# A change to a kernel

A Trainium2 kernel in raw Bass for eight cores. Each change is traced through the code before it is run; then its result is given, and at the end why.

## The inputs

From the reference program:

~~~python
D_MODEL = 1024
BATCH = 8
SEQ = 2048
DEPTH = 1
DEC_BATCH = 4
DEC_SEQ = 8192
PAST_LEN = 128
N_META = 16
GRID_W = 64
EXPAND = 2
D_MIX = EXPAND * D_MODEL
D_POOL = D_MIX // 2
D_NA = D_MIX - D_POOL
POOL_WINDOWS = (2, 4, 8, 16)
N_POOL_GROUPS = len(POOL_WINDOWS)
POOL_GROUP_W = D_POOL // N_POOL_GROUPS
NA_HEAD_DIM = 64
NA_HEADS = D_NA // NA_HEAD_DIM
NA_KR_MAX = 8
NA_KC = 16
RMS_EPS = 1e-6
D_IN = 2 * D_POOL + 4 * D_NA
kernel_name = "hymba_pool_natten_encoder"
def setup_inputs(seed: int = 0) -> dict:
    key = jax.random.key(seed)
    ks = jax.random.split(key, 12)
    f32 = jnp.float32
    return {
        "x_prompt": jax.random.normal(ks[0], (BATCH, SEQ, D_MODEL), f32),
        "x_sample": jax.random.normal(ks[1], (DEC_BATCH, DEC_SEQ, D_MODEL), f32),
        "meta_tokens": jax.random.normal(ks[2], (N_META, D_MODEL), f32),
        "norm_g": 1.0 + 0.02 * jax.random.normal(ks[3], (DEPTH, D_MODEL), f32),
        "w_in": jax.random.normal(ks[4], (DEPTH, D_MODEL, D_IN), f32) * D_MODEL ** -0.5,
        "w_pool": jax.random.normal(ks[5], (DEPTH, N_POOL_GROUPS, POOL_GROUP_W, POOL_GROUP_W), f32) * POOL_GROUP_W ** -0.5,
        "pool_scale": 1.0 + 0.02 * jax.random.normal(ks[6], (DEPTH, D_POOL), f32),
        "rpb": 0.02 * jax.random.normal(ks[7], (DEPTH, NA_HEADS, 2 * NA_KR_MAX - 1, 2 * NA_KC - 1), f32),
        "meta_bias": 0.02 * jax.random.normal(ks[8], (DEPTH, NA_HEADS, N_META), f32),
        "w_out": jax.random.normal(ks[9], (DEPTH, D_MIX, D_MODEL), f32) * D_MIX ** -0.5,
        "final_g": 1.0 + 0.02 * jax.random.normal(ks[10], (D_MODEL,), f32),
    }
~~~

## The kernel

This version passes the check below. Parts that the changes do not touch are left out, as marked.

~~~python
import re
import numpy as np
from contextlib import ExitStack
import concourse.bass as bass
import concourse.mybir as mybir
from concourse.bass_utils import run_bass_kernel_spmd
F32 = mybir.dt.float32
BF16 = mybir.dt.bfloat16
AF = mybir.ActivationFunctionType
ALU = mybir.AluOpType
NCORES = 8
D = 1024
KC = 8
# ... lines 14 to 17 left out
NMAIN = 48
NT = 51
NCH = 12
# ... lines 21 to 30 left out
class Op:
    __slots__ = ('eng', 'fn', 'deps', 'needed', 'val', 'is_dma', 'sem', 'idx', 'ent')
class Sched:
# ... lines 34 to 43 left out
        self.lastw = {}
        self.readers = {}
# ... lines 46 to 55 left out
    def heirs(self, r):
        n = self.owner(r)
        if n is None:
# ... lines 59 to 65 stand in the diff
        o.is_dma = dma is not None
        o.sem = None
        if o.is_dma:
            dma = (dma, eng == 'gpsimd')
# ... lines 70 to 74 left out
        def add(d):
            if d is None:
                return
            if (not d.is_dma) and (not o.is_dma) and d.eng == 'tensor' and eng == 'tensor':
                return
            k = id(d.sem) if d.is_dma else d.eng
            cur = deps.get(k)
            if cur is None or cur.idx < d.idx:
# ... lines 83 to 88 stand in the diff
                    add(self.lastw.get(q))
                    for d in self.readers.get(q, {}).values():
                        add(d)
# ... lines 92 to 94 left out
            add(self.lastw.get(r))
# ... lines 96 to 103 left out
        for r in reads:
            self.readers.setdefault(r, {})[(id(o.sem) if o.is_dma else eng)] = o
# ... lines 106 to 110 left out
    def flush(self):
# ... lines 112 to 117 left out
        final_dma = [(ent[0], ent[1]) for ent in self.dsem.values() if ent[1] > 0]
        with nc.Block(no_gpsimd_drain=True) as block:
            for e in ENGS:
                ops = self.q[e]
                def body(eng, ops=ops, e=e):
                    waited = {}
                    for o in ops:
                        for d, dv in o.deps:
                            sem = d.sem if d.is_dma else self.esem[d.eng]
                            val = dv if d.is_dma else d.val
                            if waited.get(id(sem), 0) >= val:
                                continue
                            eng.wait_ge(sem, val)
# ... lines 131 to 136 left out
                    if e == 'sync':
                        for sem, val in final_dma:
                            if waited.get(id(sem), 0) < val:
                                eng.wait_ge(sem, val)
                getattr(block, e)(body)
        self.reset()
def build_program():
    nc = bass.Bass('TRN2', target_bir_lowering=False)
    dt = lambda name, shape, dtype, kind: nc.dram_tensor(name, shape, dtype, kind=kind).ap()
    xall = dt('xall', [NT * 128, D], F32, 'ExternalInput')
# ... lines 147 to 151 left out
    fgb_d = dt('fgb', [128, D], F32, 'ExternalInput')
# ... lines 153 to 163 left out
    hT_d = dt('hT_s', [NCH, 128, KC, 512], BF16, 'Internal')
# ... lines 165 to 176 left out
    with ExitStack() as top:
        S = Sched(nc, top)
        bank2 = [top.enter_context(nc.psum_tensor('bankpair%d' % b, [128, 1024], F32)) for b in range(4)]
        banks = []
# ... lines 181 to 183 left out
        PS = lambda b: ('ps', b)
        sb = lambda es, name, shape, dtype: es.enter_context(nc.sbuf_tensor('sb_' + name, shape, dtype))
# ... lines 186 to 202 left out
        rec = sb(top, 'rec', [128, 8], F32)
# ... lines 204 to 208 left out
        held = [('Wq', W1, BF16), ('Wz', W1, BF16)] + [('FT%d' % i, [128, NH, 256], BF16) for i in range(4)]
# ... lines 210 to 212 left out
        first += [('Wp', [128, 8, 256], BF16), ('VH0', [128, VW], BF16), ('VH1', [128, VW], BF16), ('KMs', [128, KC, 128], BF16)]
        first += [('ctmp', [128, 128], F32), ('junk', [128, D], BF16), ('XN0', [128, D], BF16), ('XN1', [128, D], BF16)]
        first += [('HT0', H1, BF16), ('HT1', H1, BF16), ('KTs0', H1, BF16), ('KTs1', H1, BF16)]
# ... lines 216 to 222 stand in the diff
        second += [('Us%d' % i, [128, D], BF16) for i in range(2)] + [('PT%d' % i, [128, 4, 8, 128], BF16) for i in range(2)]
        second += [('KR2', [128, KC, 8, 64], BF16)] + [('VP1_%d' % q, [128, VW], BF16) for q in range(3)] + [('Us2', [128, D], BF16)]
        esz = {BF16: 2, F32: 4}
        nbytes = lambda shape, ty: int(np.prod(shape[1:])) * esz[ty]
        T = {}
# ... lines 228 to 253 left out
        at = lambda n, o=0: S.place[n][0] + o
# ... lines 255 to 275 left out
        Wq, Wz, XT = T['Wq'], T['Wz'], T['XT']
        FT, CT, XSG = several('FT', 4), several('CT', 2), several('XSG', 2)
        if True:
            Wg, Wo, UW = several('Wg', 8), several('Wo', 4), [[T['UW%d_%d' % (i, k)] for k in range(5)] for i in range(2)]
            HT3, AB, XR, TH, SG, Y, O = (several(n, k) for n, k in (('HT3_', 2), ('AB', 2), ('XR', 3), ('TH', 2), ('SG', 2), ('Y', 2), ('O', 2)))
            MIX, fgb, junk3 = T['MIX'], T['fgb'], T['junk3']
            def windows(N):
                out = []
                o = 0
                while o < N:
# ... lines 286 to 292 stand in the diff
            p3chunks = [(0, TA, 4 * c, 4) for c in range(4)] + [(TA, NMAIN - TA, 4 * c, 4) for c in range(4, NCH)]
            def p3_load(ci, q='sync'):
# ... lines 295 to 298 left out
                last = (t0 + nt == s0 + sn)
# ... lines 300 to 326 left out
            def p3_pooled(ci, cc, pb):
# ... lines 328 to 332 left out
                for k, (o, n) in enumerate(wins):
                    lastw = t0 + nt == s0 + sn and k == len(wins) - 1
# ... lines 335 to 338 left out
            def p3_gates(ci):
# ... lines 340 to 370 left out
                for fc in range(KC):
# ... lines 372 to 376 left out
                    ts = st3['tcount'] % 2; st3['tcount'] += 1
                    S.op('scalar', lambda e, ts=ts, pg=pg, N=N: e.activation(out=TH[ts][:, 0:N], in_=banks[pg][:, 0:N],
                                                                            func=AF.Tanh, scale=0.5),
                         reads=[PS(pg)], writes=[('TH', ts)])
                    S.op('vector', lambda e, ts=ts, pg=pg, N=N: e.scalar_tensor_tensor(
                        out=SG[ts][:, 0:N], in0=TH[ts][:, 0:N], scalar=1.0, in1=banks[pg][:, 0:N],
                        op0=ALU.add, op1=ALU.mult), reads=[('TH', ts), PS(pg)], writes=[('SG', ts)])
# ... lines 384 to 396 stand in the diff
                        for kc in range(16):
                            S.op('tensor', lambda e, po=po, kc=kc, cg=cg, j=j: e.matmul(
                                banks[po][:, :], MIX[:, kc, j * 128:(j + 1) * 128], Wo[kc // 4][:, kc % 4, cg * 512:(cg + 1) * 512],
                                start=(kc == 0), stop=(kc == 15)), reads=[('MIX', kc), ('Wo', kc // 4)], writes=[PS(po)])
# ... lines 401 to 406 stand in the diff
                    S.op('scalar', lambda e, ys=ys: e.activation(out=sd3[:, ys:ys + 1], in_=ssq3[:, ys:ys + 1], func=AF.Sqrt,
                                                                bias=epsb[:], scale=1.0 / D),
# ... lines 409 to 411 left out
                    S.op('vector', lambda e, ys=ys: e.scalar_tensor_tensor(
                        out=O[ys][:], in0=Y[ys][:], scalar=rs3[:, ys:ys + 1], in1=fgb[:], op0=ALU.mult, op1=ALU.mult),
# ... lines 414 to 424 left out
        if True:
            if True:
# ... lines 427 to 434 left out
                def p1_weight(i):
                    WS, W, c0 = T['WS%d' % i], (Wk if i < 4 else Wv), (3072 if i < 4 else 4096) + i % 4 * 256
                    S.op('sync', lambda e: e.dma_start(out=WS[:], in_=w_in_v[:, :, c0:c0 + 256]), writes=[('WS', i)], dma=('WS', i))
                def p1_wcast(i):
                    WS, W = T['WS%d' % i], (Wk if i < 4 else Wv)
                    evac('vector' if i % 2 else 'scalar', lambda: W[:, :, i % 4 * 256:i % 4 * 256 + 256], lambda: WS[:],
                         [('WS', i)], [('Wk' if i < 4 else 'Wv', i % 4)])
                def p1_consts():
                    S.op('gpsimd', lambda e: e.dma_start(out=bandw[:], in_=bandw_d), writes=['bandw'], dma='c7')
                    for i in range(2):
                        S.op('gpsimd', lambda e, i=i: e.dma_start(out=bande[i][:], in_=bande_d[i]), writes=[('bande', i)], dma=('c7', i))
                        S.op('gpsimd', lambda e, i=i: e.dma_start(out=inve[i][:], in_=inve_d[i]), writes=[('inve', i)], dma=('c8', i))
                    S.op('gpsimd', lambda e: e.dma_start(out=psc[:], in_=psT_d), writes=['psc'], dma='c6')
                    S.op('vector', lambda e: e.tensor_scalar(out=psc[:], in0=psc[:], scalar1=0.5, scalar2=None, op0=ALU.mult),
                         reads=['psc'], writes=['psc'])
                    S.op('gpsimd', lambda e: e.dma_start(out=mbP[:], in_=mbP_d), writes=['mbP'], dma='c9')
                    S.op('gpsimd', lambda e: e.dma_start(out=flg[:], in_=fl_d), writes=['flg'], dma='c9f')
                    S.op('gpsimd', lambda e: e.dma_start(out=Wp[:], in_=w_pool_v), writes=['Wp'], dma='wp')
                WuT = T['WuT']
                def p1_fold(dk):
                    for cg in range(2):
                        pb = nb1()
# ... lines 457 to 465 left out
                NX = 4
# ... lines 467 to 480 left out
                tile_sc = {}
                tile_xs = {}
                def p1_load(ci, j):
                    t0, nt = chunks[ci]
                    t = t0 + j
                    xs = st['xcnt'] % NX; st['xcnt'] += 1
# ... lines 487 to 493 stand in the diff
                    sc = st['scnt'] % 8; st['scnt'] += 1
                    tile_sc[(ci, j)] = sc
                    S.op('scalar', lambda e, xs=xs, sc=sc: e.activation(out=junk[:], in_=X[xs][:], func=AF.Square,
                                                                       accum_out=ssq[:, sc:sc + 1]),
                         reads=[('X', xs)], writes=['junk', ('ssq', sc)])
# ... lines 499 to 510 stand in the diff
                    tpb = bank2[0]
                    for kc in range(KC):
                        S.op('tensor', lambda e, tpb=tpb, xn=xn, kc=kc: e.matmul(
                            tpb[:, kc * 128:(kc + 1) * 128], XN[xn][:, kc * 128:(kc + 1) * 128], ident[:],
                            start=True, stop=True),
                             reads=[('XN', xn), 'ident'], writes=[PS(0), PS(1)])
                def p1_HTevac(ci, j):
                    hs = slot[ci]
                    tpb = bank2[0]
                    S.op('vector', lambda e, tpb=tpb, hs=hs, j=j: e.tensor_tensor(
                        out=HT[hs][:, :, j * 128:(j + 1) * 128],
                        in0=tpb[:, 0:1024].rearrange('p (a b) -> p a b', a=KC),
                        in1=gT[:, :].unsqueeze(2).to_broadcast([128, KC, 128]), op=ALU.mult),
                         reads=[PS(0), PS(1), 'gT'], writes=[('HT', hs)])
                def p1_K(ci, fcs):
                    t0, nt = chunks[ci]
                    N = nt * 128
                    hs = slot[ci]
                    for fc in fcs:
                        pb = nb1()
                        for kc in range(KC):
                            S.op('tensor', lambda e, pb=pb, fc=fc, kc=kc, hs=hs, N=N: e.matmul(
                                banks[pb][:, 0:N], Wk[:, kc, fc * 128:(fc + 1) * 128], HT[hs][:, kc, 0:N],
                                start=(kc == 0), stop=(kc == KC - 1)),
                                 reads=[('HT', hs), ('Wk', fc // 2)], writes=[PS(pb)])
                        kdst = lambda r0, nr, fc=fc, hs=hs: KTs[hs][:, fc, :].rearrange('p (e r c) -> p r e c', e=8, r=8)[:, r0:r0 + nr]
                        ksrc = lambda nr, pb=pb: banks[pb][:, 0:nr * 64].rearrange('p (r e c) -> p r e c', r=nr, e=8)
                        if ci < NCH:
                            evac(ev1(), lambda kdst=kdst: kdst(0, 8), lambda ksrc=ksrc: ksrc(8), [PS(pb)], [('KTs', hs)])
                        else:
                            evac('scalar' if fc % 2 else 'vector', lambda kdst=kdst: kdst(0, 4), lambda ksrc=ksrc: ksrc(4), [PS(pb)], [('KTs', hs)])
                            evac('scalar' if fc % 2 else 'vector', lambda kdst=kdst: kdst(4, 4), lambda ksrc=ksrc: ksrc(4), [PS(pb)], [('KTs', hs)])
                            evac('scalar' if fc % 2 else 'vector', lambda fc=fc: KMs[:, fc, :], lambda pb=pb: banks[pb][:, 256:384], [PS(pb)], ['KMs'])
                    if fcs[-1] < KC - 1:
                        return
                    S.op('gpsimd', lambda e, hs=hs, ci=ci: e.dma_start(out=kT_d[ci], in_=KTs[hs][:]),
                         reads=[('KTs', hs)], writes=[('kT_d', ci)], dma=('sK', hs))
                    if ci == NCH:
                        S.op('gpsimd', lambda e: e.dma_start(out=km_d, in_=KMs[:]), reads=['KMs'], writes=['km_d'], dma='sKM')
                vslot = {}
                def p1_VU(ci, j, cgs=(0, 1)):
# ... lines 552 to 558 left out
                    for cg in cgs:
                        pb = nb1()
# ... lines 561 to 565 left out
                        evac(ev1(), lambda vs=vs, cg=cg: Vs[vs][:, cg * 8:(cg + 1) * 8, 0:64],
                             lambda pb=pb: banks[pb][:, :].rearrange('p (a b) -> p a b', a=8), [PS(pb)], [('Vs', vs)])
# ... lines 568 to 583 left out
                def p1_keep(ci):
                    hs = slot[ci]
                    if ci < NCH:
                        S.op('gpsimd', lambda e: e.dma_start(out=hT_d[ci], in_=HT[hs][:]),
                             reads=[('HT', hs)], writes=[('hT_d', ci)], dma=('sH', hs))
                    else:
                        S.op('gpsimd', lambda e: e.dma_start(out=hTm_d, in_=HT[hs][:, :, 256:384]),
                             reads=[('HT', hs)], writes=['hTm_d'], dma=('sH', hs))
                pieces = [('f', i, q) for i in range(4) for q in range(4)] + [('c', i, q) for i in range(2) for q in range(2)]
                pieces += [('x', 0, q) for q in range(6)]
                def p1_tload(pi):
                    kind, i, q = pieces[pi]
                    src = {'f': lambda: ft_d[i].rearrange('p a b -> p (a b)'), 'c': lambda: ct_d[i].rearrange('p a b -> p (a b)'),
# ... lines 597 to 599 left out
                def p1_table(pi):
# ... lines 601 to 603 left out
                    res = {'f': ('FT', i), 'c': ('CT', i), 'x': ('XT', q)}[kind]
# ... lines 605 to 607 left out
                after = dict(zip(tiles, tiles[1:]))
# ... lines 609 to 612 left out
                def p1_warm(n):
                    for _ in range(n):
                        S.op('tensor', lambda e: e.matmul(banks[7][:, 0:512], Vs[3][:].rearrange('p a b -> p (a b)')[:, 0:128],
                                                                   Vs[3][:].rearrange('p a b -> p (a b)')[:, 0:512], start=True, stop=True),
                             reads=[('Vs', 3)], writes=[PS(7)])
                p1_warm(34)
                p1_front(0, 0)
                for j in range(4):
                    p1_T(0, j)
                    p1_warm(6)
                    if j < 3:
                        p1_front(0, j + 1)
                    p1_HTevac(0, j)
                p1_warm(6)
                for j in range(4):
# ... lines 628 to 657 stand in the diff
                    if idx == 0:
                        continue
# ... lines 660 to 674 stand in the diff
                            if tpi < len(pieces):
                                p1_tload(tpi); p1_tload(tpi + 1)
                        if j < ntn:
                            p1_HTevac(nxt, j)
                        if j < ntc:
                            p1_VU(ci, j)
                        if idx in (4, 5):
# ... lines 682 to 691 left out
            if True:
                HT2 = [T['HT2_%d' % i] for i in range(2)]
                QT, KR, VC, PT, PM, ATT, Us = (several(n, k) for n, k in (('QT', 3), ('KR', 3), ('VC', 2), ('PT', 2), ('PM', 2), ('ATT', 2), ('Us', 3)))
                VP = [[T['VP%d_%d' % (i, q)] for q in range(3)] for i in range(2)]
                HTm, KM, VMb = T['HTm'], T['KM'], T['VMb']
                KMR = [('KM', i) for i in range(2)]
                VMR = [('VMb', i) for i in range(8)]
                TILES = [dict(t0=0, nq=4, ch=[0], xs=0, special=0)]
                TILES += [dict(t0=(8 * i + 4) * 64, nq=8, ch=[i, i + 1], xs=None) for i in range(3)]
                TILES += [dict(t0=28 * 64, nq=4, ch=[3], xs=1, special=0)]
                TILES += [dict(t0=2048, nq=4, ch=[4, 5], xs=2, special=1)]
                TILES += [dict(t0=2048 + (8 * i + 4) * 64, nq=8, ch=[i + 5, i + 6], xs=None) for i in range(7)]
                TILES += [dict(t0=2048 + 60 * 64, nq=4, ch=[12, 13], xs=3, special=0)]
                NTL = len(TILES)
                qplace = lambda c: (c, 0 if c == 0 else 1) if c < 4 else (c + 1, 0 if c == 4 else 1)
                zg = lambda c, a=0, b=8: [('z', c, g) for g in range(a, b)]
# ... lines 708 to 717 stand in the diff
                             reads=[('hT_d', ci)], writes=[('HT2_', ci % 2)], dma=('HT2_', ci % 2))
                k_loaded = set()
                v_loaded = set()
                def k_need(i):
# ... lines 722 to 724 left out
                    src = NCH if i in (4, 13) else (i if i < 4 else i - 1)
# ... lines 726 to 736 left out
                def v_cell(dst, p0, i, cell, res, sem):
                    b = vbase(i)
                    S.op('sync', lambda e: e.dma_start(
                        out=dst[p0:p0 + 64, :], in_=v_d[b:b + 512, :].rearrange('(r c) f -> r c f', c=64)[:, cell * 8:cell * 8 + 8, :]),
                         reads=vfrom(i), writes=[res], dma=sem)
                def v_pair(tl, q):
                    for i in tl['ch']:
                        if (i, q) not in v_loaded:
                            v_loaded.add((i, q))
                            for c in range(2):
                                v_cell(VP[i % 2][q], 64 * c, i, 2 * q + 1 + c, ('VP', i % 2, q, c), ('VP', i % 2, q, c))
                def v_combo(tl, w):
                    for hh, i in enumerate(tl['ch']):
                        v_cell(VC[w], 64 * hh, i, 7 * w, ('VC', w, hh), ('VC', w, hh))
                st2 = dict(qb=6, sp=0, xp=0, us=0)
                def x_load(s, q):
                    S.op('scalar', lambda e: e.dma_start(out=XSG[q % 2][:], in_=xt_d[s].rearrange('p a b c -> p (a b c)')[:, q * 512:(q + 1) * 512]),
                         writes=[('XSG', q % 2)], dma=('XSG', q % 2))
# ... lines 755 to 773 left out
                for par in range(2):
                    S.op('sync', lambda e, par=par: e.dma_start(out=KM[par * 64:(par + 1) * 64, :, par * 16:(par + 1) * 16],
                                                               in_=km_d[par * 64:(par + 1) * 64, :, 16:32]),
                         reads=['km_d'], writes=[('KM', par)], dma=('c5', par))
                for jj in range(4):
# ... lines 779 to 785 stand in the diff
                p2_load(1)
                v_pair(TILES[0], 1)
                S.op('sync', lambda e: e.dma_start(out=HTm[:], in_=hTm_d), reads=['hTm_d'], writes=['HTm'], dma='c5h')
                def p2_convert(cb, ui):
                    gate = [('PT', ui % 2, 0)]
# ... lines 791 to 804 left out
                def p2_qmm(ci, fc, kc):
                    if kc == 0:
                        qstate[(ci, fc)] = qbank()
                    pb = qstate[(ci, fc)]
# ... lines 809 to 812 left out
                    if kc == KC - 1:
                        ta, pa = qplace(ci)
                        for hh, (t, pl) in enumerate(((ta, pa), (ta + 1, 0))):
                            evac('vector',
                                 lambda t=t, pl=pl: QT[t % 3][:, fc, :, pl * 64:pl * 64 + 64].rearrange('p s (r c) -> p s r c', r=4),
                                 lambda hh=hh: banks[pb][:, hh * 256:hh * 256 + 256].rearrange('p (r s c) -> p s r c', r=4, s=4),
                                 [PS(pb)], [('QT', t % 3)])
                def p2_zmm(c, g, kc):
                    j, cg = g // 2, g % 2
                    key = ('z', c, g)
# ... lines 823 to 833 stand in the diff
                        if cg == 1:
                            st2['us'] = (us + 1) % 3
# ... lines 836 to 843 stand in the diff
                    n = TILES[t]['nq'] * 16
                    pb = qbank()
                    for jj in range(4):
                        S.op('tensor', lambda e, jj=jj, fc=4 * G + jj: e.matmul(
                            banks[pb][32 * jj:32 * jj + 32, 0:4 * n], KM[:, fc, :], QT[t % 3][:, fc, :, 0:n],
# ... lines 849 to 854 left out
                units = [(t, s, G) for t in range(NTL) for s in range(4) for G in range(2)]
                def unit_blocks(u):
                    t, s, G = u
                    tl = TILES[t]
                    n = tl['nq'] * 16
                    out = []
                    two = len(tl['ch']) == 2
                    for k, i in enumerate(tl['ch']):
                        pairs = {0: [0], 1: [0, 1], 2: [1, 2], 3: [2]}[s]
                        for o, q in enumerate(pairs):
                            b = dict(nk=128, parts=[(i, 2 * q + 1, 2, 0)], V=VP[i % 2][q], vres=[('VP', i % 2, q, c) for c in range(2)])
                            f = {0: 2, 1: o, 2: o, 3: 3}[s]
                            if tl['xs'] is None or (two and k != tl['special']):
                                x0 = 8 * (1 - k) + (4 if tl['xs'] == 2 else 0)
                                b['E'] = (lambda hs, f=f, x0=x0, n=n: FT[f][:, hs, x0 * 16:x0 * 16 + n]); b['eres'] = ('FT', f)
                            else:
                                xi = {0: 2, 1: o, 2: o, 3: 4}[s]
                                b['E'] = (lambda hs, xi=xi: XT[:, xi, hs, :]); b['eres'] = ('XT', xi)
                            out.append(b)
                    if s in (0, 3):
                        w = s // 3
                        nk = 64 * len(tl['ch'])
                        b = dict(nk=nk, parts=[(i, 7 * w, 1, 64 * k) for k, i in enumerate(tl['ch'])], V=VC[w],
                                 vres=[('VC', w, k) for k in range(len(tl['ch']))])
                        if tl['xs'] is None:
                            b['E'] = (lambda hs: CT[w][:, hs, :]); b['eres'] = ('CT', w)
                        else:
                            xi = 3 + 2 * w
                            b['E'] = (lambda hs: XT[0:nk, xi, hs, :]); b['eres'] = ('XT', xi)
                        out.append(b)
                        if G == 1 and two:
                            out = out[-1:] + out[:-1]
                    return out
                def p2_qk(ui, bi):
                    t, s, G = units[ui]
                    n = TILES[t]['nq'] * 16
                    ps = ui % 2
                    bl = unit_blocks(units[ui])[bi]
                    nk = bl['nk']
# ... lines 894 to 904 left out
                    S.op('scalar', lambda e: e.activation(
                        out=PT[ps][0:nk, bi, :, 0:n].rearrange('p (a b) q -> p a b q', a=2),
                        in_=bank2[sp][0:nk, :].rearrange('p (a m) -> p a m', a=2)[:, :, 0:4 * n].rearrange('p a (b q) -> p a b q', b=4),
                        func=AF.Exp, scale=0.125),
                         reads=[PS(2 * sp), PS(2 * sp + 1)], writes=[('PT', ps, bi)])
                    hs = slice(G * 8, G * 8 + 8)
# ... lines 911 to 966 stand in the diff
                        p2_qmm(0, fc, kc)
                run = dict(fill=[], left=0)
                def unit_begin(ui):
                    t, s, G = units[ui]
                    tl = TILES[t]
                    if s == 0 and G == 0:
# ... lines 973 to 981 left out
                def unit_step(ui, b):
                    t, s, G = units[ui]
                    nb = len(unit_blocks(units[ui]))
                    for _ in range(-(-len(run['fill']) // max(run['left'], 1))):
                        p2_fill(*run['fill'].pop(0))
                    run['left'] -= 1
                    if s == 3 and G == 1 and b == nb - 1 and t + 1 < NTL:
                        for g in range(2):
                            p2_meta(t + 1, g)
# ... lines 991 to 1001 stand in the diff
                    t, s, G = units[ui]
                    tl = TILES[t]
                    nxt = TILES[t + 1] if t + 1 < NTL else None
                    if G == 0:
                        if s == 0:
                            v_pair(tl, 2)
                            v_combo(tl, 1)
                        elif nxt:
                            if s == 1:
                                v_combo(nxt, 0)
                            else:
                                v_pair(nxt, s - 2)
                    for q in xplan.get(ui, ([], None))[0]:
                        x_exp(q)
                    if ui in xplan:
                        for q in xplan[ui][1][1]:
                            x_load(xplan[ui][1][0], q)
                    if t == NTL - 1 and s == 0 and G == 1:
                        p3_weights(range(0, 6))
                        p3_load(0, 'gpsimd')
                for G in range(2):
                    p2_meta(0, G)
                steps = [(ui, b) for ui in range(len(units)) for b in range(len(unit_blocks(units[ui])))]
                assert len(steps) % 2 == 0
                for k in range(0, len(steps), 2):
                    for ui, b in steps[k:k + 2]:
                        if b == 0:
# ... lines 1029 to 1044 stand in the diff
                p3_gates(ci)
                p3_out(ci)
            S.flush()
    return nc
def _band(n, left, right):
    tp = np.arange(128)[:, None] - 8
    bl = np.zeros((128, 4, n), np.float32)
# ... lines 1052 to 1065 left out
    kr, kc, qr, qc, ok = np.broadcast_arrays(kr, kc, qr, qc, ok)
    ri = np.clip(kr - qr + 7, 0, 14)
    ci = np.clip(kc - qc + 15, 0, 30)
# ... lines 1069 to 1082 left out
    kr, kc = _cells(cell, 2)
# ... lines 1084 to 1089 left out
    kr, kc = _cells(cell, 1)
# ... lines 1091 to 1101 left out
def _rows_ok(kr, qr, bottom, clipped):
    q = qr + (4 if bottom else 0)
    rs = q - 4
    if clipped:
        rs = np.zeros_like(q)
# ... lines 1107 to 1111 left out
        kr, kc = _cells(cell, 2)
# ... lines 1113 to 1123 left out
def kernel(x_prompt, x_sample, meta_tokens, norm_g, w_in, w_pool, pool_scale, rpb, meta_bias, w_out, final_g):
# ... lines 1125 to 1137 left out
    fgb = np.ascontiguousarray(np.broadcast_to(final_g[None, :], (128, D)))
# ... lines 1139 to 1148 left out
        half = i % 2
        xs = x_sample[i // 2]
# ... lines 1151 to 1159 left out
        xall = np.concatenate([x_prompt[i], own, halo, metax], axis=0)
# ... lines 1161 to 1168 left out
    res = run_bass_kernel_spmd(nc, in_maps, core_ids=list(range(NCORES)))
# ... lines 1170 to 1176 left out
~~~

## The check

Each version is built for the chip and then run in the instruction-level simulator with its race detector on. The run must end, and the outputs must be finite and agree with the reference within bounds. A version can fail by a data race, a semaphore race, a deadlock, NaN or inf, wrong values, a read of memory that it has not written, or a refusal by the build. The simulator fills memory that was never written with NaN and refuses most reads of bytes that still belong to an earlier tile. The race detector takes semaphore waits and drains, with what follows from them, as order. Queue order serves between TensorE's matmuls and transposes, except in the row-tile case below; on another engine it does not order a compute instruction's write after an earlier compute instruction's read, whatever the distance. It also counts as data races, when nothing orders them, two engines on one PSUM bank and 32-partition quadrant, reads included; two matmuls from different row tiles of one tiling mode into one bank and quadrant; and two Pool instructions in which different Q7 cores both read or both write the same 16 partitions, the cores being counted from each operand's start partition. A wait on an engine's compute instruction covers its earlier compute instructions. Most reads of SBUF or PSUM bytes last written under another tensor's name are refused, padding included.

## Change 1, to the kernel above

~~~diff
--- before.py
+++ after.py
@@ -59,7 +59,7 @@
             return []
         a, z, ph = self.place[n]
         return [q for q, m in self.owned.items() if self.place[m][2] < ph and self.place[m][0] < z and a < self.place[m][1]]
-    def op(self, eng, fn, reads=(), writes=(), dma=None, after=()):
+    def op(self, eng, fn, reads=(), writes=(), dma=None, after=(), over=()):
         o = Op()
         o.eng = eng; o.fn = fn; o.needed = False; o.val = None; o.idx = self.n
         self.n += 1
@@ -83,6 +83,10 @@
                 deps[k] = d
         for r in list(reads) + list(after):
             add(self.lastw.get(r))
+        for r in over:
+            add(self.lastw.get(r))
+            for d in self.readers.get(r, {}).values():
+                add(d)
         for r in writes:
             if r not in self.lastw:
                 for q in self.heirs(r):
@@ -216,7 +220,7 @@
         first += [('Vs%d' % i, [128, NH, 65], BF16) for i in range(4)] + [('Wk', W1, BF16), ('Wv', W1, BF16)]
         second = [('HT2_0', H1, BF16), ('HT2_1', H1, BF16), ('KR0', [128, KC, 8, 64], BF16)]
         second += [('VP0_%d' % q, [128, VW], BF16) for q in range(3)] + [('VC%d' % w, [128, VW], BF16) for w in range(2)]
-        second += [('VMb', [128, 2, 2, 4, 65], BF16), ('KM', [128, KC, 32], BF16), ('HTm', [128, KC, 128], BF16)]
+        second += [('VMb', [128, 2, 264], BF16), ('KM', [128, KC, 32], BF16), ('HTm', [128, KC, 128], BF16)]
         second += [('PM%d' % i, [128, 2, 4, 128], BF16) for i in range(2)]
         second += [('QT%d' % i, [128, KC, 4, 128], BF16) for i in range(2)] + [('KR1', [128, KC, 8, 64], BF16)]
         second += [('QT2', [128, KC, 4, 128], BF16)] + [('ATT%d' % i, [128, D], BF16) for i in range(2)]
@@ -286,7 +290,7 @@
                     out.append((o, min(112, N - o)))
                     o += 112
                 return out
-            st3 = dict(pbk=0, tcount=0, xrc=0, ycount=0)
+            st3 = dict(pbk=0, tcount=0, ycount=0)
             def nextbank():
                 b = st3['pbk']; st3['pbk'] = (b + 1) % 8
                 return b
@@ -384,13 +388,14 @@
                     S.op('vector', lambda e, ts=ts, fc=fc, N=N: e.tensor_tensor(
                         out=MIX[:, 8 + fc, 0:N], in0=AB[cs][:, fc, :], in1=SG[ts][:, 0:N], op=ALU.mult),
                          reads=[('SG', ts), ('AB', cs, fc)], writes=[('MIX', 8 + fc)])
+            def p3_res(t):
+                S.op('sync', lambda e: e.dma_start(out=XR[t % 3][:], in_=xall[t * 128:(t + 1) * 128, :]),
+                     writes=[('XR', t % 3)], dma=('XR', t % 3))
             def p3_out(ci):
                 s0, sn, t0, nt = p3chunks[ci]
                 for j in range(nt):
                     t = t0 + j
-                    xr = st3['xrc'] % 3; st3['xrc'] += 1
-                    S.op('sync', lambda e, xr=xr, t=t: e.dma_start(out=XR[xr][:], in_=xall[t * 128:(t + 1) * 128, :]),
-                         writes=[('XR', xr)], dma=('XR', xr))
+                    xr = t % 3
                     ys = st3['ycount'] % 2; st3['ycount'] += 1
                     for cg in range(2):
                         po = nextbank()
@@ -401,6 +406,8 @@
                         S.op('vector', lambda e, po=po, cg=cg, ys=ys, xr=xr: e.tensor_tensor(
                             out=Y[ys][:, cg * 512:(cg + 1) * 512], in0=banks[po][:, :], in1=XR[xr][:, cg * 512:(cg + 1) * 512],
                             op=ALU.add), reads=[PS(po), ('XR', xr)], writes=[('Y', ys)])
+                    if t + 3 < NMAIN:
+                        p3_res(t + 3)
                     S.op('scalar', lambda e, ys=ys: e.activation(out=junk3[:], in_=Y[ys][:], func=AF.Square,
                                                                 accum_out=ssq3[:, ys:ys + 1]),
                          reads=[('Y', ys)], writes=['junk3', ('ssq3', ys)])
@@ -487,7 +494,7 @@
                     tile_xs[(ci, j)] = xs
                     S.op('sync', lambda e, xs=xs, t=t: e.dma_start(out=X[xs][:], in_=xall[t * 128:(t + 1) * 128, :]),
                          writes=[('X', xs)], dma=('X', xs))
-                def p1_front(ci, j):
+                def p1_sum(ci, j):
                     if (ci, j) not in tile_xs:
                         p1_load(ci, j)
                     xs = tile_xs[(ci, j)]
@@ -499,12 +506,17 @@
                     S.op('scalar', lambda e, sc=sc: e.activation(out=sd[:, sc:sc + 1], in_=ssq[:, sc:sc + 1], func=AF.Sqrt,
                                                                 bias=epsb[:], scale=1.0 / D),
                          reads=[('ssq', sc), 'epsb'], writes=[('sd', sc)])
+                def p1_scale(ci, j):
+                    xs, sc = tile_xs[(ci, j)], tile_sc[(ci, j)]
                     S.op('vector', lambda e, sc=sc: e.reciprocal(rstd[:, sc:sc + 1], sd[:, sc:sc + 1]),
                          reads=[('sd', sc)], writes=[('rstd', sc)])
                     xn = sc % 2
                     S.op('vector', lambda e, xs=xs, xn=xn, sc=sc: e.tensor_scalar(
                         out=XN[xn][:], in0=X[xs][:], scalar1=rstd[:, sc:sc + 1], scalar2=None, op0=ALU.mult),
                          reads=[('X', xs), ('rstd', sc)], writes=[('XN', xn)])
+                def p1_front(ci, j):
+                    p1_sum(ci, j)
+                    p1_scale(ci, j)
                 def p1_T(ci, j):
                     sc = tile_sc[(ci, j)]
                     xn = sc % 2
@@ -628,30 +640,39 @@
                     p1_load(1, j)
                 for i in range(4, 8):
                     p1_weight(i)
-                p1_consts()
+                p1_wcast(0)
+                p1_wcast(1)
+                p1_K(0, [0, 1])
+                p1_wcast(2)
+                p1_front(1, 0)
+                p1_K(0, [2, 3])
+                p1_wcast(3)
+                p1_front(1, 1)
+                p1_K(0, [4, 5])
+                p1_T(1, 0)
+                p1_K(0, [6])
+                p1_HTevac(1, 0)
+                p1_front(1, 2)
+                p1_T(1, 1)
+                p1_K(0, [7])
+                p1_HTevac(1, 1)
+                p1_front(1, 3)
                 p1_keep(0)
-                p1_wcast(0)
+                for i in range(4, 8):
+                    p1_wcast(i)
+                p1_sum(2, 0)
+                p1_T(1, 2)
+                p1_VU(0, 0, (0,))
+                p1_HTevac(1, 2)
+                p1_T(1, 3)
+                p1_scale(2, 0)
+                p1_VU(0, 1, (0,))
+                p1_HTevac(1, 3)
+                p1_VU(0, 2, (0,))
+                p1_sum(2, 1)
+                p1_VU(0, 3, (0,))
                 for j in range(4):
-                    if j < 3:
-                        p1_wcast(j + 1)
-                    else:
-                        p1_front(1, 0)
-                        p1_front(1, 1)
-                    p1_K(0, [2 * j, 2 * j + 1])
-                for j in range(4):
-                    p1_T(1, j)
-                    if j < 2:
-                        p1_front(1, j + 2)
-                        p1_warm(5)
-                    p1_HTevac(1, j)
-                    p1_wcast(4 + j)
-                p1_keep(1)
-                for j in range(4):
-                    p1_K(1, [2 * j, 2 * j + 1])
-                    if j == 2:
-                        p1_front(2, 0)
-                for j in range(4):
-                    p1_VU(0, j)
+                    p1_VU(0, j, (1,))
                 tpi = 0
                 p1_tload(0); p1_tload(1)
                 for idx, ci in enumerate(order):
@@ -660,15 +681,17 @@
                     ntc = chunks[ci][1]
                     nxt = order[idx + 1] if idx + 1 < len(order) else None
                     ntn = chunks[nxt][1] if nxt is not None else 0
-                    if idx > 1:
-                        p1_keep(ci)
+                    p1_keep(ci)
+                    if idx == 3:
+                        p1_consts()
                     for j in range(4):
                         if j < ntn:
                             p1_T(nxt, j)
                             if (nxt, j) in after:
-                                p1_front(*after[(nxt, j)])
-                        if idx > 1:
-                            p1_K(ci, [2 * j, 2 * j + 1])
+                                p1_scale(*after[(nxt, j)])
+                                if after[(nxt, j)] in after:
+                                    p1_sum(*after[after[(nxt, j)]])
+                        p1_K(ci, [2 * j, 2 * j + 1])
                         if idx >= 2 and j % 2 == 1 and tpi < len(pieces):
                             p1_table(tpi); p1_table(tpi + 1)
                             tpi += 2
@@ -708,10 +731,15 @@
                 qg = lambda c: [('q', c, fc) for fc in range(KC)]
                 FILL = {0: zg(0) + qg(1), 1: zg(1) + qg(2), 2: zg(2) + qg(3), 3: zg(3) + zg(NCH, 0, 2), 4: qg(4)}
                 for t in range(5, 11):
-                    FILL[t] = zg(t - 1) + qg(t)
-                FILL[11] = zg(10, 0, 5) + qg(11)
-                FILL[12] = zg(10, 5) + zg(11, 0, 3)
-                FILL[13] = zg(11, 3)
+                    FILL[t] = zg(t - 1, 0, 6) + qg(t)
+                FILL[11] = zg(10, 0, 6) + qg(11)
+                FILL[12] = zg(10, 6) + zg(11) + zg(9, 6)
+                FILL[13] = [f for c in (8, 7, 6, 5, 4) for f in zg(c, 6)]
+                back = {9: (0, 0), 8: (0, 1), 7: (0, 2), 6: (0, 3), 5: (1, 0), 4: (1, 1)}
+                def p2_reload(c):
+                    b, k = back[c]
+                    S.op('sync', lambda e: e.dma_start(out=HT2[b][:, :, k * 128:(k + 1) * 128], in_=hT_d[c][:, :, 384:512]),
+                         reads=[('hT_d', c)], writes=[('HT2_', b, k)], dma=('HT2q', b, k), over=[('HT2_', b)])
                 def p2_load(ci):
                     if ci < NCH:
                         S.op('sync', lambda e: e.dma_start(out=HT2[ci % 2][:], in_=hT_d[ci]),
@@ -779,7 +807,7 @@
                     for par in range(2):
                         p0 = 32 * jj + 16 * par
                         S.op('sync', lambda e, jj=jj, par=par, p0=p0: e.dma_start(
-                            out=VMb[p0:p0 + 16, :, par, jj, :],
+                            out=VMb[p0:p0 + 16, :, (2 * (jj % 2) + par) * 65:(2 * (jj % 2) + par) * 65 + 65],
                             in_=v_d[VM + 16:VM + 32, :].rearrange('m (g q f) -> m g q f', g=2, q=8)[:, :, 2 * jj + par, :]),
                              reads=[('v_d', NT - 1)], writes=[('VMb', 2 * jj + par)], dma=('c5v', 2 * jj + par))
                 v_pair(TILES[0], 0); v_combo(TILES[0], 0)
@@ -823,11 +851,15 @@
                     if kc == 0:
                         qstate[key] = qbank()
                     pb = qstate[key]
-                    src = HTm if c == NCH else HT2[c % 2]
+                    src, p, res = HT2[c % 2], j, ('HT2_', c % 2)
+                    if c == NCH:
+                        src, res = HTm, 'HTm'
+                    elif c in back and j == 3:
+                        src, p, res = HT2[back[c][0]], back[c][1], ('HT2_',) + back[c]
                     S.op('tensor', lambda e: e.matmul(
-                        banks[pb][:, :], src[:, kc, j * 128:(j + 1) * 128], Wz[:, kc, cg * 512:(cg + 1) * 512],
+                        banks[pb][:, :], src[:, kc, p * 128:(p + 1) * 128], Wz[:, kc, cg * 512:(cg + 1) * 512],
                         start=(kc == 0), stop=(kc == KC - 1)),
-                         reads=['HTm' if c == NCH else ('HT2_', c % 2), 'Wz'], writes=[PS(pb)])
+                         reads=[res, 'Wz'], writes=[PS(pb)])
                     if kc == KC - 1:
                         us = st2['us']
                         evac('scalar', lambda: Us[us][:, cg * 512:(cg + 1) * 512], lambda: banks[pb][:, :], [PS(pb)], [('Us', us)])
@@ -836,8 +868,12 @@
                             r = (c * 4 + j) * 128
                             S.op('scalar', lambda e: e.dma_start(out=u_d[r:r + 128, :], in_=Us[us][:]),
                                  reads=[('Us', us)], writes=[('u_d', c * 4 + j)], dma=('sU', us))
-                        if g == 7 and c < NCH:
+                        if c < 10 and g == (5 if c in back else 7):
                             p2_load(c + 2)
+                        if c in (10, 11) and g == 7:
+                            for q in back:
+                                if back[q][0] == c % 2:
+                                    p2_reload(q)
                 def p2_fill(kind, c, g, kc):
                     (p2_zmm if kind == 'z' else p2_qmm)(c, g, kc)
                 def p2_meta(t, G):
@@ -911,56 +947,61 @@
                     S.op('vector', lambda e: e.tensor_tensor(
                         out=PT[ps][0:nk, bi, :, 0:n], in0=PT[ps][0:nk, bi, :, 0:n], in1=bl['E'](hs), op=ALU.mult),
                          reads=[('PT', ps, bi), bl['eres']], writes=[('PT', ps, bi)])
-                def p2_pvmeta(ui, par):
+                def p2_pvmeta(ui, opens):
                     t, s, G = units[ui]
-                    n = TILES[t]['nq'] * 16
-                    S.op('tensor', lambda e: e.matmul(
-                        banks[4 + par][:, 0:260], PM[t % 2][:, G, s, :], VMb[:, G, par, :, :].rearrange('p a b -> p (a b)'),
-                        start=True, stop=False), reads=[('PM', t % 2, G)] + VMR, writes=[PS(4 + par)])
-                def p2_pv(ui, par, bi, last):
+                    for half in range(2):
+                        rows = slice(64 * half, 64 * half + 64)
+                        S.op('tensor', lambda e, half=half, rows=rows: e.matmul(
+                            banks[4 + half][:, 0:260], PM[t % 2][rows, G, s, :], VMb[rows, G, 0:260],
+                            start=(opens or half == 1), stop=False), reads=[('PM', t % 2, G)] + VMR, writes=[PS(4 + half)])
+                def p2_pv(ui, half, bi, opens, last):
                     t, s, G = units[ui]
-                    n = TILES[t]['nq'] * 16
                     ps = ui % 2
                     bl = unit_blocks(units[ui])[bi]
                     nk = bl['nk']
-                    for jj in range(4):
+                    for q in range(4):
+                        jj, par = 2 * half + q // 2, q % 2
                         h = 2 * (4 * G + jj) + par
-                        S.op('tensor', lambda e, jj=jj, h=h: e.matmul(
-                            banks[4 + par][:, jj * 65:(jj + 1) * 65], PT[ps][0:nk, bi, par * 4 + jj, :],
-                            bl['V'][0:nk, h * 65:(h + 1) * 65], start=False, stop=(last and jj == 3)),
-                             reads=bl['vres'] + [('PT', ps, bi)], writes=[PS(4 + par)])
-                def p2_norm(ui, par):
+                        S.op('tensor', lambda e, q=q, jj=jj, par=par, h=h: e.matmul(
+                            banks[4 + half][:, q * 65:(q + 1) * 65], PT[ps][0:nk, bi, par * 4 + jj, :],
+                            bl['V'][0:nk, h * 65:(h + 1) * 65], start=(opens and q == 0), stop=(last and q == 3)),
+                             reads=bl['vres'] + [('PT', ps, bi)], writes=[PS(4 + half)])
+                def p2_norm(ui, half):
                     t, s, G = units[ui]
                     tl = TILES[t]
                     n = tl['nq'] * 16
                     at = (ui // 2) % 2
-                    ab = 4 + par
+                    ab = 4 + half
                     accv = lambda: banks[ab][0:n, 0:260].rearrange('p (a b) -> p a b', a=4)
-                    rs = slice(par * 4, par * 4 + 4)
+                    rs = slice(half * 4, half * 4 + 4)
+                    c0 = (8 * G + 4 * half) * 64
                     S.op('vector', lambda e: e.reciprocal(rec[0:n, rs], accv()[:, :, 64]),
-                         reads=[PS(ab)], writes=[('rec', par)])
+                         reads=[PS(ab)], writes=[('rec', half)])
                     S.op('vector', lambda e: e.tensor_tensor(
-                        out=ATT[at][0:n, :].rearrange('p (a b c) -> p a b c', a=8, b=2)[:, 4 * G:4 * G + 4, par, :], in0=accv()[:, :, 0:64],
+                        out=ATT[at][0:n, c0:c0 + 256].rearrange('p (a c) -> p a c', a=4), in0=accv()[:, :, 0:64],
                         in1=rec[0:n, rs].unsqueeze(2).to_broadcast([n, 4, 64]), op=ALU.mult),
-                         reads=[PS(ab), ('rec', par)], writes=[('ATT', at)])
-                    if G == 1 and par == 1:
+                         reads=[PS(ab), ('rec', half)], writes=[('ATT', at)])
+                    if G == 1 and half == 1:
                         t0 = tl['t0']
-                        late.append(lambda: S.op('sync', lambda e: e.dma_start(
+                        late.append(lambda: S.op('gpsimd' if 9 <= t < 13 else 'sync', lambda e: e.dma_start(
                             out=at_d[t0:t0 + n * 4, :].rearrange('(r c) f -> r c f', c=64)[:, 16 * s:16 * s + 16, :], in_=ATT[at][0:n, :]),
                              reads=[('ATT', at)], writes=[('at_d', t, s)], dma=('sA', at)))
-                def pv_steps(ui):
-                    nb = len(unit_blocks(units[ui]))
-                    steps = [[], [], []]
-                    steps[0].append(lambda: p2_pvmeta(ui, 0))
-                    for bi in range(nb - 1):
-                        steps[0].append(lambda bi=bi: p2_pv(ui, 0, bi, False))
-                    steps[1].append(lambda: p2_pv(ui, 0, nb - 1, True))
-                    steps[1].append(lambda: p2_norm(ui, 0))
-                    steps[1].append(lambda: p2_pvmeta(ui, 1))
-                    for bi in range(nb):
-                        steps[1 if bi < 2 else 2].append(lambda bi=bi: p2_pv(ui, 1, bi, bi == nb - 1))
-                    steps[2].append(lambda: p2_norm(ui, 1))
-                    return steps
+                nblk = [len(unit_blocks(u)) for u in units]
+                first_step = [sum(nblk[:i]) for i in range(len(units))]
+                def pv_plan(ui):
+                    nb = nblk[ui]
+                    nn = nblk[ui + 1] if ui + 1 < len(units) else 2
+                    even = ui + 1 == len(units) or first_step[ui + 1] % 2 == 0
+                    opens = even and nn == 2
+                    lead = [lambda bi=bi: p2_pv(ui, 0, bi, bi == 0 and not opens, False) for bi in range(nb - 1)]
+                    tail = lambda last: [lambda: p2_pv(ui, 0, nb - 1, False, last)]
+                    half1 = [lambda bi=bi: p2_pv(ui, 1, bi, False, bi == nb - 1) for bi in range(nb)]
+                    n0, n1 = [lambda: p2_norm(ui, 0)], [lambda: p2_norm(ui, 1)]
+                    if nn == 2:
+                        return 0 if even else 1, opens, {0: lead, 1: tail(True) + n0 + half1 + n1}
+                    if even:
+                        return 2, False, {0: lead, 1: tail(False), 2: n0 + half1 + n1}
+                    return 1, False, {0: lead, 1: tail(True) + n0 + half1[:2], 2: half1[2:] + n1}
                 late = []
                 for fc in range(KC):
                     for kc in range(KC):
@@ -991,11 +1032,8 @@
                     if b == 1:
                         while late:
                             late.pop(0)()
-                    for f in pv_steps(ui - 1)[b] if ui > 0 and b < 3 else []:
+                    for f in pv_plan(ui - 1)[2].get(b, []) if ui > 0 else []:
                         f()
-                    if nb == 2 and b == 1 and ui > 0:
-                        for f in pv_steps(ui - 1)[2]:
-                            f()
                     if b == nb - 1:
                         unit_end(ui)
                 def unit_end(ui):
@@ -1029,16 +1067,22 @@
                             unit_begin(ui)
                         p2_qk(ui, b)
                     for ui, b in steps[k:k + 2]:
+                        if ui > 0 and pv_plan(ui - 1)[0] == b:
+                            p2_pvmeta(ui - 1, pv_plan(ui - 1)[1])
+                    for ui, b in steps[k:k + 2]:
                         unit_step(ui, b)
-                for part in pv_steps(len(units) - 1):
+                p2_pvmeta(len(units) - 1, True)
+                for part in pv_plan(len(units) - 1)[2].values():
                     for f in part:
                         f()
                 while late:
                     late.pop(0)()
         if True:
+            for t in range(3):
+                p3_res(t)
+            S.op('sync', lambda e: e.dma_start(out=fgb[:], in_=fgb_d), writes=['fgb'], dma='c6b')
             p3_at(0)
             p3_weights(range(6, 12))
-            S.op('sync', lambda e: e.dma_start(out=fgb[:], in_=fgb_d), writes=['fgb'], dma='c6b')
             for ci in range(len(p3chunks)):
                 if ci + 1 < len(p3chunks):
                     p3_load(ci + 1)
~~~

### Trace

**Step 1. Hunks in order.**
- `op` gains `over`: it waits on a resource's last writer and readers without recording a write.
- `VMb` becomes `[128, 2, 264]`, smaller than the former 1040 elements per partition.
- `xrc` goes. `p3_res(t)` loads `XR[t % 3]`, first for t = 0..2, then t+3 after tile t's two adds.
- `p1_front` splits into `p1_sum` and `p1_scale`. The phase 1 prologue is reordered, `p1_consts` moves to idx 3, and `p1_keep` runs for every idx ≥ 1.
- `FILL` postpones groups 6 and 7 of chunks 4..9. `p2_reload` puts those 128 columns into `HT2` slices.
- The PV accumulators regroup by head half. Meta matmuls use 64 rows each, in banks 4 and 5, and `pv_plan` replaces `pv_steps`.
- The pair loop emits `p2_pvmeta` between the `p2_qk` calls and the `unit_step` calls. `fgb` loads earlier.

**Step 2. XR.** `p3_res(t+3)` writes slot t % 3 and is traced after both adds of tile t, which read `('XR', xr)`. The write collects those readers. Tile 47 issues nothing, since 50 < 48 is false. Tiles 0..2 are loaded before the loop. Closed.

**Step 3. Phase 1.** Does each tile get sum, scale, then T? Chunk 1 uses whole `p1_front` calls. (2,0) gets `p1_sum(2, 0)` and then `p1_scale(2, 0)`; (2,1) gets its sum in the prologue. At idx 1, `p1_T(2,0)` is followed by `p1_scale` of (2,1) and `p1_sum` of (2,2). XN alternates with sc % 2; the tracked `('XN', xn)` orders reuse. Chunk 0's K columns are covered as 0..5, 6, 7, so the store fires once. `p1_keep(0)` is explicit and keep(1) comes at idx 1. The slots inside `p1_VU` are left out.

**Step 4. HT2 reloads.** Chunk 9 at g = 5 loads chunk 11 into `HT2[1]`; its j = 3 columns are needed later. `zg(10,6)` ends at g = 7 and reloads 9, 8, 7, 6 into `HT2[0]`. `over=[('HT2_', b)]` adds the matmuls that read chunk 10, including the one just emitted. `zg(11)` does the same for 5 and 4 in `HT2[1]`. `zg(9,6)` follows and reads `('HT2_',0,0)`, written by then. FILL[13] reads 8, 7, 6, 5, 4, all reloaded. The source is `hT_d[c][:, :, 384:512]`, which is j = 3. Closed by the `over` line.

**Step 5. VMb layout.** Row 32·jj + 16·par goes to column block 2·(jj%2)+par. For half 1, jj = 2 and 3 occupy rows 64..127 and blocks 0..3. `p2_pv` uses `jj, par = 2 * half + q // 2, q % 2` and column q·65, which agrees. `p2_norm` writes heads 8G+4·half onward, contiguous because h = 8G + 2jj + par. The line clearing VMb's other cells is left out.

**Step 6. Row tiles.** Meta half 0 (rows 0..63) goes to bank 4 and half 1 (rows 64..127) to bank 5, so the two never share a bank. Can an nk = 64 block at row 0 meet the row-64 meta in bank 5? Single-chunk tiles have nk = 64 combos at bi = 1. The four 128-row matmuls of bi = 0 into the same bank stand between them and use both row groups. That leaves only a small doubt.

**Step 7. Start flags.** The Trainium skill's PSUM page says that `first_mm` clears the written bits of the whole bank over the quadrants written, and later matmuls overwrite clear columns and add to set ones. Not opened by meta, bank 4 opens with `bi == 0 and not opens`, q = 0; the other q blocks overwrite and meta then adds. Bank 5 always opens with meta. The even plan leaves bank 4 without a stop, which that page says has no observable effect on hardware. Closed on hardware.

**Step 8. Where do PV reads fall against PT overwrites?** `PT` has two slots, `ps = ui % 2`. In the pair loop both `p2_qk` calls come before either `unit_step`. The danger is a pair (ui, last), (ui+1, 0): `p2_qk(ui+1, 0)` writes `PT[(ui+1) % 2]` block 0, the slot that still holds unit ui-1.

Count steps. Tile 0 has one chunk, so every unit has 2 blocks: 16 steps, even. Tile 1 has two chunks: s = 0 gives 1+1+1 = 3 per G, s = 1 and 2 give 4, s = 3 gives 3. Its units start at 16, 19, 22, 26, 30, 34, 38, 41, ending at 44. Each such tile takes 28 steps, so parity repeats.

Take ui = 8 (tile 1, s 0, G 0): first step 16, 3 blocks. `pv_plan(7)` has nn = 3, even true, hence `return 2, False, {0: lead, 1: tail(False), 2: n0 + half1 + n1}`. The pairs are (8,0),(8,1) and then (8,2),(9,0).

In the second pair the emission is `p2_qk(8,2)`, `p2_qk(9,0)`, `p2_pvmeta(7)`, `unit_step(8,2)`. `p2_qk(9,0)` writes `PT[1]`, block 0, all eight heads, by the exp and the table multiply. `unit_step(8,2)` then runs `half1`, whose first entry is `p2_pv(7, 1, 0, ...)`, reading `PT[7 % 2] = PT[1]`, block 0. Those are unit 9's weights.

**Step 9. Does the removed code share this?** `pv_steps` put `steps[1 if bi < 2 else 2]`: the second accumulator's blocks 0 and 1 ran at b = 1, in the earlier pair, and step 2 read only blocks 2 and up, which `p2_qk(9,0)` leaves alone. The new even plan moves blocks 0 and 1 to b = 2, past the overwrite.

Is it a race instead? The exp's write of `('PT', 1, 0)` waits for the lead reads of unit 7, and the late matmul waits for the last writer of that resource. Every access is ordered, only to the wrong generation.

**Step 10. Other trips.** ui = 14 (s 3, G 0) starts at 38, with 3 blocks and even, so unit 13's half 1 reads block 0 of unit 15. Four-block even units such as ui = 10 pair (10,2),(10,3), with no next-unit qk: clean. ui = 9 starts at 19 (odd); its b = 1 and 2 share a pair: clean. Two-block units always start even: clean. So two units in eight around each two-chunk tile get foreign weights on a third to a half of their blocks, in half of their heads.

The denominator comes from the same wrong weights, so results stay finite. The attention part is small beside the residual, which leaves some room for a loose bound; the bounds themselves are not printed.

**Step 11. Forecast.** Buffers, flags and reloads close. The overwritten PT block is certain on every schedule, ordered and finite, so neither a race nor NaN should come first. The forecast is wrong attention values, with residual doubt over the bound's size and the row tiles of Step 6.

Verdict before the run: it gives wrong values (chance of passing: 21 in 100).

### Result

The version failed with a data race.

~~~text
PsumBankConflict: PSUM bank conflict (core 0): PE WRITE(bankpair2) and the earlier PE WRITE(bankpair2) both use PSUM bank 5, partitions 0-31, and nothing orders them: the earlier instruction is PE instruction #2622 and engine PE is only synchronized with PE instructions through #2604. PSUM collision: two Tensor Engine matmuls from different row tiles (stationary operands at SBUF partitions 64 and 0, tiling mode 64x128) write the same PSUM bank quadrant (partitions 0-127 and 0-127) without ordering. The PE array runs different row tiles of one tiling mode concurrently; on trn2 this is NRT error 1004 (PSUM_COLLISION) at 4 or more fp32 columns per matmul and silently wrong sums at 1-2 columns.
Prior Instruction I-12289 :  PE Matmult out=[dt.float32@bankpair2_set+512:[[1024, 128], [1, 260]]] in=[dt.bfloat16@sb_VMb_set+33792:[[528, 64], [1, 260]], dt.bfloat16@sb_PM0_set+65920:[[1024, 64], [1, 128]]] start_tensor_calc=True stop_tensor_calc=False tile_size=(64, 128) tile_position=(64, 0) 
Current Instruction I-12311 :  PE Matmult out=[dt.float32@bankpair2_set+512:[[1024, 128], [1, 65]]] in=[dt.bfloat16@sb_VC1_set+260:[[1040, 64], [1, 65]], dt.bfloat16@sb_PT0_set+1280:[[4096, 64], [1, 128]]] start_tensor_calc=False stop_tensor_calc=False tile_size=(64, 128) tile_position=(0, 0) 
~~~

## Trying a fix

Step 6 asks about this pair but lets it pass. The prior instruction is `p2_pvmeta` half 1, rows 64..127 into bank 5. The current one is `p2_pv` half 1 with `VC1` at 260, h = 4, and `PT0` at 1280 = 1024 + 2·128: block 1, G = 0, the 64-row combo of tile 0, s = 3. The 128-row block between them waits for nothing, so PE stays synchronized through #2604, short of #2622. The new `rows` slice set this off; `add` drops every tensor-to-tensor wait. A repair must order the combo after the meta matmul; one own-engine wait in `p2_pv` serves all single-chunk combos and keeps the halves. The fault of Step 8 is mended too: three-block even units return to reading blocks 0 and 1 at b = 1. Plan 2's closing meta gets its missing stop.

~~~diff
--- before.py
+++ after.py
@@ -60,5 +60,5 @@
         a, z, ph = self.place[n]
         return [q for q, m in self.owned.items() if self.place[m][2] < ph and self.place[m][0] < z and a < self.place[m][1]]
-    def op(self, eng, fn, reads=(), writes=(), dma=None, after=(), over=()):
+    def op(self, eng, fn, reads=(), writes=(), dma=None, after=(), over=(), apart=()):
         o = Op()
         o.eng = eng; o.fn = fn; o.needed = False; o.val = None; o.idx = self.n
@@ -73,8 +73,8 @@
             o.sem = ent[0]; o.ent = ent
         deps = {}
-        def add(d):
+        def add(d, own=False):
             if d is None:
                 return
-            if (not d.is_dma) and (not o.is_dma) and d.eng == 'tensor' and eng == 'tensor':
+            if (not own) and (not d.is_dma) and (not o.is_dma) and d.eng == 'tensor' and eng == 'tensor':
                 return
             k = id(d.sem) if d.is_dma else d.eng
@@ -84,4 +84,6 @@
         for r in list(reads) + list(after):
             add(self.lastw.get(r))
+        for r in apart:
+            add(self.lastw.get(r), True)
         for r in over:
             add(self.lastw.get(r))
@@ -954,5 +956,6 @@
                         S.op('tensor', lambda e, half=half, rows=rows: e.matmul(
                             banks[4 + half][:, 0:260], PM[t % 2][rows, G, s, :], VMb[rows, G, 0:260],
-                            start=(opens or half == 1), stop=False), reads=[('PM', t % 2, G)] + VMR, writes=[PS(4 + half)])
+                            start=(opens or half == 1), stop=(half == 0 and pv_plan(ui)[0] == 2)),
+                             reads=[('PM', t % 2, G)] + VMR, writes=[PS(4 + half)])
                 def p2_pv(ui, half, bi, opens, last):
                     t, s, G = units[ui]
@@ -966,5 +969,6 @@
                             banks[4 + half][:, q * 65:(q + 1) * 65], PT[ps][0:nk, bi, par * 4 + jj, :],
                             bl['V'][0:nk, h * 65:(h + 1) * 65], start=(opens and q == 0), stop=(last and q == 3)),
-                             reads=bl['vres'] + [('PT', ps, bi)], writes=[PS(4 + half)])
+                             reads=bl['vres'] + [('PT', ps, bi)], writes=[PS(4 + half)],
+                             apart=[PS(5)] if half == 1 and q == 0 and nk == 64 else [])
                 def p2_norm(ui, half):
                     t, s, G = units[ui]
@@ -993,5 +997,5 @@
                     nn = nblk[ui + 1] if ui + 1 < len(units) else 2
                     even = ui + 1 == len(units) or first_step[ui + 1] % 2 == 0
-                    opens = even and nn == 2
+                    opens = even and nn < 4
                     lead = [lambda bi=bi: p2_pv(ui, 0, bi, bi == 0 and not opens, False) for bi in range(nb - 1)]
                     tail = lambda last: [lambda: p2_pv(ui, 0, nb - 1, False, last)]
@@ -1000,7 +1004,7 @@
                     if nn == 2:
                         return 0 if even else 1, opens, {0: lead, 1: tail(True) + n0 + half1 + n1}
-                    if even:
+                    if even and nn == 4:
                         return 2, False, {0: lead, 1: tail(False), 2: n0 + half1 + n1}
-                    return 1, False, {0: lead, 1: tail(True) + n0 + half1[:2], 2: half1[2:] + n1}
+                    return 0 if even else 1, opens, {0: lead, 1: tail(True) + n0 + half1[:2], 2: half1[2:] + n1}
                 late = []
                 for fc in range(KC):
~~~

The first combo matmul of half 1 waits for the bank's last matmul, and that wait covers the meta one; bank 4 keeps both on rows 0..63. Eight units gain such a wait, always on an earlier instruction, so no deadlock arises. Blocks 0 and 1 are now read before the next writer of their slot. The left-out dependency lines likely treat an own-engine wait like any other. Placement of phase 3 tiles over the reloaded `HT2` slices remains the chief unknown. Chance of passing: 74 in 100.

The patched version failed with a data race.

~~~text
RaceCondition: Single-core race (core 0)
WRITE(sb_HT3_0) without proper synchronization with prior op READ(sb_HT2_0) which is PE instruction #9907, but this WRITE is only synchronized with PE instructions through #9874. The current op is SDMA packets on SWDGE queue 0 (qPoolDynamic) engines 0,1,2,3,4,5,6,7,8,9,10,11,12,13,14,15 (#135 on engine 0).
Prior Instruction I-20396 :  PE Matmult out=[dt.float32@bankpair3_set+512:[[1024, 128], [1, 512]]] in=[dt.bfloat16@sb_Wz_set+512:[[8192, 128], [1, 512]], dt.bfloat16@sb_HT2_0_set+256:[[4096, 128], [1, 128]]] start_tensor_calc=True stop_tensor_calc=False tile_size=(128, 128) tile_position=(0, 0) 
[cut]
~~~

### A second try, on top of the first

The bank 5 conflict is gone; the run now reaches tile 13 and shows a fault that it hid. PE #9907 reads `HT2_0` at +256, slice k = 2, with `Wz` at +512, cg = 1: chunk 7, group 7, the 25th of the 80 matmuls in FILL[13]. `unit_end` issues `p3_load(0, 'gpsimd')` in that tile at s = 0, G = 1, and its write of `HT3_0` is synchronized through PE #9874 only. The message is cut after that. Formerly tile 13 read only `HT2[1]`; the new FILL[13] line keeps `HT2[0]` in use through chunks 8, 7 and 6. A repair must finish `HT2[0]` in tile 12. Exchanging those groups with six of chunk 11 keeps both counts, 96 and 80. Slice reads are also recorded under `('HT2_', b)`, so overlapping writers find them.

~~~diff
--- before.py
+++ after.py
@@ -736,6 +736,6 @@
                     FILL[t] = zg(t - 1, 0, 6) + qg(t)
                 FILL[11] = zg(10, 0, 6) + qg(11)
-                FILL[12] = zg(10, 6) + zg(11) + zg(9, 6)
-                FILL[13] = [f for c in (8, 7, 6, 5, 4) for f in zg(c, 6)]
+                FILL[12] = zg(10, 6) + zg(11, 0, 2) + [f for c in (9, 8, 7, 6) for f in zg(c, 6)]
+                FILL[13] = zg(11, 2) + zg(5, 6) + zg(4, 6)
                 back = {9: (0, 0), 8: (0, 1), 7: (0, 2), 6: (0, 3), 5: (1, 0), 4: (1, 1)}
                 def p2_reload(c):
@@ -862,5 +862,5 @@
                         banks[pb][:, :], src[:, kc, p * 128:(p + 1) * 128], Wz[:, kc, cg * 512:(cg + 1) * 512],
                         start=(kc == 0), stop=(kc == KC - 1)),
-                         reads=[res, 'Wz'], writes=[PS(pb)])
+                         reads=[res, res[:2] if c < NCH else 'HTm', 'Wz'], writes=[PS(pb)])
                     if kc == KC - 1:
                         us = st2['us']
~~~

All reads of `HT2[0]` are now traced in tile 12, before the load of `HT3_0`, which then collects them. Tile 13 uses only `HT2[1]`, as before the change. Chunk 11 ends with group 7 in tile 13, so slices for 5 and 4 are reloaded before their groups. Groups still come in pairs for `Us`. What remains open is a later phase 3 overlap resting on left-out placement lines, or the values themselves. Chance of passing: 77 in 100.

The patched version passed the check.

The run confirms both mended conflicts together, with no run on a chip. The patch cures them: a completion wait orders the meta matmul, and `HT2[0]` is finished before the load. No run tested the `pv_plan`, `stop` or `res[:2]` hunks alone. Given up: queue order alone at eight combos, and the late meta before three-block units that start even. "A repair must order the combo after the meta matmul" is too narrow: a meta matmul of full height, as before the change, would remove the pair as well. "A repair must finish `HT2[0]` in tile 12" is false: a later `p3_load(0, 'gpsimd')` would likely serve.

## Why change 1 failed

The check decides the first case: queue order serves between TensorE's matmuls and transposes, "except in the row-tile case below", and `add` drops every tensor-to-tensor dependency. Before the change the meta matmul took `PM[t % 2][:, G, s, :]`, all 128 rows, so the 64-row combos met no second row tile of their mode. On a chip, the Trainium skill's PSUM page says that such writes raise the collision when concurrent; whether the full-height matmuls between them prevent overlap is not settled.

The second fault follows another rule: a load into reused bytes needs every read of the earlier tile traced and recorded before it. The old `zg(11, 3)` kept tile 13 on `HT2[1]`. Whether the reported read was traced after the load, or before it and not found by `heirs`, rests on left-out lines. The last patch covers both, by the order of `FILL` and by `res[:2]`, and the run does not tell them apart.

The trace in hindsight. Step 6 had the right pair and dropped it: "The four 128-row matmuls of bi = 0 into the same bank stand between them and use both row groups." It took intervening matmuls for order. Only a wait or an explicit drain could close the doubt, and none was quoted.

Step 4 closed the reloads without setting FILL[13] against `p3_load(0, 'gpsimd')` in the same tile. It checked that the slices were filled before their reads, and not who takes the bytes next. So "Buffers, flags and reloads close" in Step 11 was false.

Step 8's emission order holds on recount: `p2_qk(9,0)` writes `PT[1]` block 0 before unit 7's `half1` reads it. The first try moved those reads ahead. Step 11's "so neither a race nor NaN should come first" was false: that the PT accesses are ordered says nothing about other pairs, and the bank 5 pair raced. Step 10's share is also off: unit 13 has four blocks, so one overwritten block is a quarter, below its "third to a half".

To carry over. When a matmul is split into 64-row halves, list every other matmul into each half's PSUM bank with its start partition and height. Two different row tiles of one mode in one bank and quadrant need a wait or a drain between them; the checker here did not accept queue order or full-height matmuls between them. When reads of a buffer are postponed, look up the first later load into its bytes.
